# A change to a kernel

A Trainium2 kernel in raw Bass. Each change is traced through the code before it is run; then its result is given, and at the end why.

## The inputs

From the reference program:

~~~python
D_MODEL = 2048
BATCH = 1
SEQ = 512
DEPTH = 1
DEC_BATCH = 8
DEC_SEQ = 1
PAST_LEN = 512
PAGE_SIZE = 128
ATTN_HEADS = 8
ATTN_HEAD_DIM = 128
IDX_HEADS = 16
IDX_HEAD_DIM = 64
TOPK_MAX = 256
Q_BLOCK = 128
RET_HEADS = 8
RET_DK = 128
RET_DV = 128
RET_CHUNK = 128
ROPE_BASE = 10000.0
D_FF = 4 * D_MODEL
EPS = 1e-6
MIX_WIDTH = ATTN_HEADS * ATTN_HEAD_DIM + RET_HEADS * RET_DV
PROJ_SPLITS = (ATTN_HEADS * ATTN_HEAD_DIM, ATTN_HEAD_DIM, ATTN_HEAD_DIM,
               IDX_HEADS * IDX_HEAD_DIM, IDX_HEAD_DIM, IDX_HEADS,
               RET_HEADS * RET_DK, RET_HEADS * RET_DK, RET_HEADS * RET_DV, RET_HEADS * RET_DV)
PROJ_WIDTH = sum(PROJ_SPLITS)
kernel_name = 'dsa_retention_parallel_hybrid_step'
_drawn_inputs = setup_inputs
def setup_inputs(seed: int = 0) -> dict:
    key = jax.random.key(seed)
    ks = jax.random.split(key, 17)
    n_pages = PAST_LEN // PAGE_SIZE
    used = DEC_BATCH * n_pages
    n_pool = used + max(1, used // 4)
    f32 = jnp.float32
    gamma = 1.0 - jnp.exp2(-5.0 - jnp.arange(RET_HEADS, dtype=f32))
    ret_std = jnp.sqrt(1.0 / (1.0 - gamma ** 2)) * (RET_DK ** -0.5)
    page_table = jax.random.permutation(ks[6], n_pool)[:used].reshape(DEC_BATCH, n_pages).astype(jnp.int32)
    return {
        'x_prompt': jax.random.normal(ks[0], (BATCH, SEQ, D_MODEL), f32),
        'x_sample': jax.random.normal(ks[1], (DEC_BATCH, DEC_SEQ, D_MODEL), f32),
        'cache_k': jax.random.normal(ks[2], (n_pool, PAGE_SIZE, ATTN_HEAD_DIM), f32),
        'cache_v': jax.random.normal(ks[3], (n_pool, PAGE_SIZE, ATTN_HEAD_DIM), f32),
        'cache_idx_k': jax.random.normal(ks[4], (n_pool, PAGE_SIZE, IDX_HEAD_DIM), f32),
        'state_ret': jax.random.normal(ks[5], (DEC_BATCH, RET_HEADS, RET_DK, RET_DV), f32) * ret_std[None, :, None, None],
        'page_table': page_table,
        'norm1_g': 1.0 + 0.02 * jax.random.normal(ks[7], (D_MODEL,), f32),
        'w_in': jax.random.normal(ks[8], (D_MODEL, PROJ_WIDTH), f32) * (D_MODEL ** -0.5),
        'idx_k_norm_g': 1.0 + 0.02 * jax.random.normal(ks[9], (IDX_HEAD_DIM,), f32),
        'idx_k_norm_b': 0.02 * jax.random.normal(ks[10], (IDX_HEAD_DIM,), f32),
        'w_out': jax.random.normal(ks[11], (MIX_WIDTH, D_MODEL), f32) * (MIX_WIDTH ** -0.5),
        'norm2_g': 1.0 + 0.02 * jax.random.normal(ks[12], (D_MODEL,), f32),
        'w_up': jax.random.normal(ks[13], (D_MODEL, D_FF), f32) * (D_MODEL ** -0.5),
        'w_down': jax.random.normal(ks[14], (D_FF, D_MODEL), f32) * (D_FF ** -0.5),
        'final_norm_g': 1.0 + 0.02 * jax.random.normal(ks[15], (D_MODEL,), f32),
    }
def setup_inputs(seed=0):
    import zlib
    import numpy as np
    out = dict(_drawn_inputs(seed))
    spreads = {}
    factors = {'norm2_g': 3.364, 'final_norm_g': 2.733}
    for name, (base, spread) in spreads.items():
        noise = np.random.default_rng([zlib.crc32(name.encode()), seed]).standard_normal(out[name].shape)
        drawn = base * np.exp(spread * noise) if base else spread * noise
        out[name] = __import__('jax').numpy.asarray(drawn.astype(out[name].dtype))
    for name, factor in factors.items():
        out[name] = (out[name] * factor).astype(out[name].dtype)
    return out
~~~

## The kernel

This version passes the check below. Parts that the changes do not touch are left out, as marked.

~~~python
from contextlib import ExitStack, contextmanager
import concourse.bass as bass
from concourse import mybir
P = 128
D = 2048
KT = D // P
NP_, NS = 512, 8
T = NP_ + NS
HT = T // 2
QB = NP_ // P
NH = 8
IH, ID = 16, 64
TOPK = 128
PAGES = 4
CL = PAGES * P
CW = CL + 2
# ... lines 17 to 19 left out
EPS = 1e-6
MASKED = -1e30
TAKEN = -3.0e38
OFF_QA, OFF_KA, OFF_VA, OFF_QI = 0, 1024, 1152, 1280
OFF_KI, OFF_QR, OFF_KR, OFF_VR, OFF_GR = 2304, 2384, 3408, 4432, 5456
KIWI = ID + IH
RING = 4
TILE_QI, TILE_QA, TILE_VA, TILE_HEAD, TILE_OUT, TILE_MLP = 2, 10, 18, 19, 51, 67
TAKEN0 = 2
UNITS = 2 * TILE_MLP + NCHUNK * (2 * CH + KT)
LAST_TILE, LAST_UNIT = TILE_MLP + 24 * (NCHUNK - 1), UNITS - 2 * CH - KT
# ... lines 31 to 36 left out
def unit_of(tile):
    return 2 * tile
class Chain:
    def __init__(self, eng, sem):
        self.eng, self.sem, self.n, self.at = eng, sem, 0, 0
    def __call__(self, ins):
# ... lines 43 to 48 stand in the diff
        with self.eng.Fori(0, count) as i:
            self.at, self.n = at + i * per, n
            yield i
            assert self.n - n == per, f"{self.n - n} steps in a round, not {per}"
        self.at, self.n = at, n + count * per
def build(nc, x_prompt, x_sample, cache_k, cache_v, cache_idx_k, state_ret, page_table, norm1_g, w_in,
          idx_k_norm_g, idx_k_norm_b, w_out, norm2_g, w_up, w_down, final_norm_g, shapes_const, rotary, decay,
          y_p, y_s, k_p, v_p, ik_p, rs_p, k_s, v_s, ik_s, rs_s):
    ctx = ExitStack()
    with ctx:
        BASE = 16512
        def at(name, offset, shape, dt=F32):
            return nc.alloc_sbuf_tensor_at(name, shape, dt, offset=BASE + offset)
        def sem(name):
            return ctx.enter_context(nc.semaphore(name))
        a_hi = at("a_hi", 0, [P, KT, T], F32R)
# ... lines 65 to 72 left out
        x_in = at("x_in", M0, [P, QB, D])
        kpages = at("kpages", M0, [P, NS * PAGES, P])
        vpages = at("vpages", M0 + 16640, [P, NS * PAGES, P])
        R0 = 140800
        xr = at("xr", R0, [P, KT, T])
        qi = at("qi", R0, [P, 8, T])
        qa = at("qa", R0 + 16640, [P, NH, T])
        ipages = at("ipages", R0 + 16640, [P, NS * PAGES, ID])
# ... lines 81 to 99 left out
        for name, shape, dt, nbytes in (
                ("const", [P, 368], F32, 1472), ("ones", [P, P], F32, 512), ("gcol", [P, 48], F32, 192),
                ("rb", [P, T], F32, 2080), ("kt", [P, T], F32, 2080), ("vtok", [P, QB, P], F32, 2048),
                ("vs", [NS, P], F32, 512), ("kit", [P, T], F32, 2080), ("wi", [P, 5, IH], F32, 320),
                ("am", [P, QB - 1, NP_], BF16, 3072), ("st", [P, 96], F32, 384), ("pt_i", [1, 32], I32, 128)):
# ... lines 105 to 108 left out
        const, ones, gcol, rb, kt, vtok, vs, kit, wi, am, st, pt_i = small.values()
        assert o <= 188960
        kit_o = at("kit_o", 174080 + AM_OFFSET, [P, NP_])
        cs = at("cs", 188960, [P, 2, T])
        H0 = 193120
        xs_in = at("xs_in", H0, [NS, D])
        graw = at("graw", H0 + 8192, [48, P])
        lng = at("lng", H0 + 8704, [P, 2, ID])
        rdiag = at("rdiag", H0 + 11296, [P, 5, P])
# ... lines 118 to 120 left out
        kiwi = at("kiwi", H0 + 11296, [KIWI, T])
# ... lines 122 to 124 left out
        score = at("score", H0, [P, QB - 1, NP_])
        score_s = at("score_s", H0 + 6144, [NS, CW])
# ... lines 127 to 150 left out
        ident, cmask = const[:, 0:P], const[:, P:2 * P]
        zeta, gamma = const[:, 256:288].rearrange("p (k h) -> p k h", h=NH), const[:, 288:296]
        expand, fold = const[0:NS, 296:360], const[0:64, 360:368]
        g1, g2, gf = gcol[:, 0:16], gcol[:, 16:32], gcol[:, 32:48]
        G = ctx.enter_context(nc.psum_tensor("product", [P, 4, 512], F32))
        B = ctx.enter_context(nc.psum_tensor("banks", [P, 4, 512], F32))
        def pair(p, rows=P):
            return G[0:rows, 2 * p:2 * p + 2, 0:HT]
        def halves(x):
            return x.rearrange("p (a b) -> p a b", a=2)
        def one(i):
            return bass.ds(i, 1)
        def row(x, i):
            return x[:, one(i), :].rearrange("p o n -> p (o n)")
        QOFF = [0, 128, 384, 768]
        KOFF = [0, 512, 896, 1152]
        xt_dram = nc.dram_tensor("x_transposed", (P, KT * T), F32).ap()
        s_raw = [sem(f"weights_loaded_{u}") for u in range(2)]
# ... lines 169 to 179 stand in the diff
        (s_pi, s_pk, s_pv, s_qis, s_st, s_sk, s_ss, s_sr, s_sw, s_scs, s_ams, s_qam, s_at, s_ak, s_aq, s_ax,
         s_nms, s_exps, s_ps, s_dg, s_apt, s_so) = (
            sem(n) for n in (
                "ipages_loaded", "kpages_loaded", "vpages_loaded", "sample_iq", "ipages_turned", "sample_ik",
                "sample_dots", "sample_relu", "sample_weighed", "sample_scores", "sample_mask", "sample_q",
                "kpages_turned", "sample_k", "sample_qk", "mask_spread", "sample_max", "sample_exp", "sample_p",
                "own_diag", "sample_p_turned", "sample_o"))
        (s_qc, s_swap, s_rq, s_rk, s_xp, s_xd, s_nm, s_exp, s_pn, s_dh, s_rs, s_rst, s_rso, s_rv, s_vbd, s_sq,
         s_th, s_hs, s_head) = (
            sem(n) for n in (
# ... lines 190 to 193 left out
        (s_t1h, s_t1p, s_t1, s_xb, s_n2, s_n2m, s_n2v, s_n2s, s_rb2, s_t2h, s_t2, s_b, s_nf, s_nfm, s_nfv, s_nfs, s_yt,
         s_yx, s_ye, s_out, s_rn, s_chain) = (
            sem(n) for n in (
# ... lines 197 to 199 left out
        s_fin = [sem("rows_scaled_vector"), sem("rows_scaled_scalar")]
        block = ctx.enter_context(nc.Block())
        @block.sync
        def _(sp):
            def load_unit(slot, n, src, cols=P):
                if not isinstance(n, int) or n >= 2:
                    sp.wait_ge(s_lo, n - 1)
# ... lines 207 to 235 stand in the diff
            load_unit(0, unit_of(TILE_VA), rows(w_in, 0, OFF_VA))
            load_unit(1, unit_of(TILE_VA) + 1, rows(w_in, 1, OFF_VA))
            with sp.Fori(0, NH) as i:
                for u in range(8):
                    off = (OFF_VR, OFF_QR, OFF_KR, OFF_GR)[u // 2]
                    load_unit(u % 2, unit_of(TILE_HEAD) + 8 * i + u, rows(w_in, u % 2, off + P * i))
                    if u == 4:
                        sp.wait_ge(s_head, i + 1)
                        sp.dma_start(dh[:, :], decay[one(i), :, :].rearrange("a p n -> (a p) n")).then_inc(s_dh, 16)
                        sp.wait_ge(s_rso, 16 * i + 16)
                        sp.dma_start(rs[:, :, :], state_ret[:, one(i), :, :].rearrange("b a d e -> d (b a) e")
                                     ).then_inc(s_rs, 16)
            with sp.Fori(0, KT // 2) as i:
# ... lines 249 to 259 left out
            sp.wait_ge(s_kvo, 64)
            sp.wait_ge(s_rst, 16 * NH + 16)
            sp.wait_ge(s_rso, 16 * NH + 16)
            for n, (s, count, tb, half) in enumerate(PIECES):
                sp.wait_ge(s_fin[s], count)
                cols = slice(half * D // 2, (half + 1) * D // 2)
                sp.dma_start(y_p[0, tb * P:(tb + 1) * P, cols], out_t[:, tb, cols]).then_inc(s_out, 16)
            sp.wait_ge(s_fin[1], ACT_PIECES + 1)
            sp.dma_start(y_s.rearrange("b o d -> (b o) d"), out_s[:, :]).then_inc(s_out, 16)
            sp.wait_ge(s_out, 16 * (2 * QB + 1))
        @block.gpsimd
        def _(pool):
# ... lines 272 to 278 left out
            def low_units(first, last):
                with pool.Fori(0, (last - first) // RING) as i:
                    for u in range(RING):
                        slot, raw = (first + u) % RING, u % 2
                        pool.wait_ge(s_hi, first + 4 * i + u + 1)
                        pool.wait_ge(s_raw[raw], 16 * (2 * i + (first + u) // 2 + 1))
# ... lines 285 to 293 left out
        def _(pe):
            def unit(n, slot, hi, lo, out, first, last, k0=0, cols=P, ready=None, ready_at=0):
                pe.wait_ge(s_lo, n + 1)
                for k in range(8):
                    if ready is not None:
                        if ready is s_t1:
                            pe.wait_ge(*((s_t1p, k0 + k + 1) if k0 + k < NH else (s_t1, k0 + k + 1 - NH)))
                        else:
                            pe.wait_ge(ready, ready_at + k0 + k + 1)
                    for part, (w, a) in enumerate(((w_hi, hi), (w_hi, lo), (w_lo, hi))):
                        for half in range(2):
                            last_mm = nc.tensor.matmul(
                                out[:, half, :], w[:, slot, k, 0:cols], a[:, k0 + k, half * HT:(half + 1) * HT],
                                start=(first and k == 0 and part == 0), stop=(last and k == 7 and part == 2))
                return last_mm
            def tile(m, m_static, n, base_unit, cols=P, ready=None, between=None):
                out = pair(m_static % 2)[0:cols]
                if m_static >= 2:
                    pe.wait_ge(s_evac, m - 1)
                a = unit(n, base_unit % RING, a_hi, a_lo, out, True, False, 0, cols, ready)
                a.then_inc(s_used, 1)
                if between:
                    between()
                b = unit(n + 1, (base_unit + 1) % RING, a_hi, a_lo, out, False, True, 8, cols, ready)
                b.then_inc(s_used, 1)
            def turn(out, x, n):
                return nc.tensor.transpose(out, x, ident[0:n, 0:n])
# ... lines 321 to 345 stand in the diff
                    last = turn(B[:, b, tb * rows_:(tb + 1) * rows_], src[:, tb * P:(tb + 1) * P], rows_)
                last.then_inc(s_y, 1)
                turn(B[0:NS, b + 1, 0:rows_], src[:, NP_:T], rows_).then_inc(s_y, 1)
            def turn_kiwi():
                pe.wait_ge(s_rbd, 1)
                turn_tokens(1, kiwi, KIWI, 1, 0)
            def turn_index_keys():
                pe.wait_ge(s_ln, 1)
                pe.wait_ge(s_yd, 4)
                for tb in range(QB):
                    last = turn(B[:, 0, tb * P:(tb + 1) * P], ki_dup[:, tb, :], P)
                last.then_inc(s_kit, 1)
                turn(B[:, 1, 0:NS], ki_dup[0:NS, 4, :], NS)
# ... lines 359 to 367 stand in the diff
                         unit_of(TILE_QI + 2 + u))
            qi_tile(6)
# ... lines 370 to 377 stand in the diff
                        pe.wait_ge(s_evac, TILE_QA)
                    mm(B[:, j % 4, 0:P * (b + 1)], qi[:, h // 2, b * P:(b + 1) * P],
                       (kit, kit_o)[h % 2][:, 0:P * (b + 1)]).then_inc(s_is, 1)
                    j += 1
            pe.wait_ge(s_pi, 16 * NS * PAGES)
            pe.wait_ge(s_qis, 1)
            for step in range(NS + 2):
                if step < NS:
                    if step >= 2:
                        pe.wait_ge(s_sk, step - 1)
                    for g in range(0, PAGES, 2):
                        last = turn(G[:, step % 2, g // 2 * P:(g // 2 + 1) * P],
                                    ipages[:, PAGES * step + g:PAGES * step + g + 2, :].rearrange("p a d -> p (a d)"), P)
# ... lines 391 to 406 left out
            pe.wait_ge(s_pk, 16 * NS * PAGES)
# ... lines 408 to 429 left out
            def turn_sample_probs():
# ... lines 431 to 435 left out
                mm(B[0:NS, 1, 0:64], fold, diag_s[:, :]).then_inc(s_apt, 1)
            tile(TILE_VA, TILE_VA, unit_of(TILE_VA), unit_of(TILE_VA), between=turn_sample_probs)
            pe.wait_ge(s_xd, TAKEN0)
            pe.wait_ge(s_pv, 16 * NS * PAGES)
# ... lines 440 to 445 left out
            mm(B[:, 1, 0:64], vs[:, :], pown_s[:, :]).then_inc(s_so, 1)
            with pe.Fori(0, NH) as i:
# ... lines 448 to 454 left out
                def values_and_scores():
# ... lines 456 to 461 left out
                    turn(B[0:NS, fill(1), 0:P], rv[:, NP_:T], P).then_inc(s_xp, 1)
# ... lines 463 to 466 left out
                def output_and_decay():
# ... lines 468 to 481 left out
                    turn(B[0:NS, fill(16), 0:P], rk[:, NP_:T], P).then_inc(s_xp, 1)
# ... lines 483 to 494 left out
                for j in range(2):
                    x = fill(17 + j)
                    pe.wait_ge(s_xd, e0 + TAKEN0 + 17)
                    mm(B[:, x, :], ks_tok[:, :], vbd[:, 4 * j:4 * j + 4, :]).then_inc(s_xp, 1)
# ... lines 499 to 512 left out
                for n, cols in enumerate((slice(0, NP_), slice(NP_, T))):
                    pe.wait_ge(s_sq, 2 * i + 1 + n)
                    mm(B[:, fill(22 + n), 0:cols.stop - cols.start], ones[:, :], rv[:, cols]).then_inc(s_xp, 1)
# ... lines 516 to 519 left out
            pe.wait_ge(s_n2, KT + 1)
# ... lines 521 to 527 left out
            def down(m0, n0, ready_at, t, u):
                pe.wait_ge(s_evac, m0 + CH + t - 1)
                unit(n0 + 16 + t, (unit_of(TILE_MLP) + u) % RING, b_hi, b_lo, pair((TILE_MLP + u) % 2), True, True,
                     ready=s_b, ready_at=ready_at).then_inc(s_used, 1)
            def turn_rows(f):
# ... lines 533 to 538 left out
                turn(B[0:NS, b + 1, 0:P], yt[:, f % 2, NP_:T], P).then_inc(s_yx, 1)
# ... lines 540 to 557 left out
            turn_rows(KT - 1)
        @block.scalar
        def _(act):
            def high(n, slot, raw, cols=P, first=False):
                act.wait_ge(s_raw[raw], 16 * (n // 2 + 1) if isinstance(n, int) else n)
                if not first:
                    act.wait_ge(s_used, n - 3)
                nc.scalar.copy(w_hi[:, slot, :, 0:cols], w_raw[:, raw, :, 0:cols]).then_inc(s_hi, 1)
            def high_at(base, four_i, u):
                act.wait_ge(s_raw[u % 2], 8 * four_i + 16 * ((base + u) // 2 + 1))
                act.wait_ge(s_used, four_i + base + u - 3)
# ... lines 569 to 606 stand in the diff
            act.wait_ge(s_lnv, 1)
            act_fn(st[:, 10:15], st[:, 5:10], ACT.Sqrt).then_inc(s_lns, 1)
            act.wait_ge(s_ln, 1)
            act.dma_start(ik_p[0].rearrange("(k p) d -> p k d", p=P), ki_dup[:, 0:QB, 0:ID]).then_inc(s_rst, 16)
# ... lines 611 to 620 stand in the diff
                    act_fn(relu_p[:, j % 2, 0:P * (b + 1)], B[:, j % 4, 0:P * (b + 1)], ACT.Relu).then_inc(s_rl, 1)
                    j += 1
            act.wait_ge(s_ss, NS)
# ... lines 624 to 632 stand in the diff
                    act.wait_ge(s_aq, b - 1)
                nc.scalar.copy(kt_b[:, b % 2, 0:CL], B[:, b % 2, :])
                nc.scalar.copy(kt_b[:, b % 2, CL:CL + 1], kt[:, NP_ + b:NP_ + b + 1]).then_inc(s_ak, 1)
            act.wait_ge(s_nms, 1)
            act_fn(p_s[:, :], p_s[:, :], ACT.Exp, bias=st[0:64, 42:43], accum_out=st[0:64, 43:44]).then_inc(s_exps, 1)
            for u in range(2):
                high(unit_of(TILE_HEAD) + 2 + u, (unit_of(TILE_HEAD) + 2 + u) % RING, u)
# ... lines 640 to 642 left out
            with act.Fori(0, NH) as i:
                base, i8 = unit_of(TILE_HEAD) + 4, 8 * i
# ... lines 645 to 652 left out
                for b in range(QB):
                    act.wait_ge(s_nm, 4 * i + b + 1)
                    n = slice(QOFF[b], QOFF[b] + P * (b + 1))
                    act_fn(p_h[:, n], p_h[:, n], ACT.Exp, bias=st[:, 25 + b:26 + b],
                           accum_out=st[:, 29 + b:30 + b]).then_inc(s_exp, 1)
# ... lines 658 to 668 left out
                act.wait_ge(s_evac, TILE_HEAD + 4 * i + 4)
                act_fn(t2[:, :], rg[:, :], ACT.Tanh, scale=0.5).then_inc(s_th, 1)
                act.wait_ge(s_xd, 24 * i + TAKEN0 + 20)
                act_fn(rv[:, 0:NP_], ro[:, 0:NP_], ACT.Square).then_inc(s_sq, 1)
                act.wait_ge(s_xd, 24 * i + TAKEN0 + 22)
                act_fn(rv[:, NP_:T], ro[:, NP_:T], ACT.Square).then_inc(s_sq, 1)
                act.dma_start(rs_p[0, one(i), :, :].rearrange("a d e -> (a d) e"), rst[:, :]).then_inc(s_rst, 16)
                act.dma_start(rs_s[:, one(i), :, :].rearrange("b a d e -> d (b a) e"), rs[:, :, :]).then_inc(s_rso, 16)
                act.wait_ge(s_xd, 24 * i + TAKEN0 + 24)
                act_fn(rk[:, :], rv[:, :], ACT.Sqrt).then_inc(s_hs, 1)
            act.wait_ge(s_used, unit_of(TILE_OUT))
            for k in range(KT):
                if k == KT - 1:
                    act.wait_ge(s_head, NH + 1)
                nc.scalar.copy(a_hi[:, k, :], mix[:, k, :]).then_inc(s_t1h, 1)
            act.dma_start(xr[:, :, :].rearrange("p k t -> p (k t)"), xt_dram).then_inc(s_xb, 16)
# ... lines 685 to 688 left out
            for k in range(KT):
                act_fn(a_hi[:, k, :], xr[:, k, :], ACT.Identity, scale=g2[:, k:k + 1]).then_inc(s_t2h, 1)
            act.wait_ge(s_n2v, 1)
            act_fn(ny[:, :], nv[:, :], ACT.Sqrt).then_inc(s_n2s, 1)
            first, last_down = unit_of(TILE_MLP) + 4, UNITS - KT
# ... lines 694 to 696 left out
            def rows_of(f):
# ... lines 698 to 700 left out
                nc.scalar.copy(out_s[:, f * P:(f + 1) * P], B[0:NS, b + 1, 0:P]).then_inc(s_ye, 1)
# ... lines 702 to 705 left out
            for f in range(KT - 5, KT):
                if f == KT - 1:
                    act.wait_ge(s_nfv, 1)
                    act_fn(st[:, 75:80], st[:, 70:75], ACT.Sqrt).then_inc(s_nfs, 1)
                rows_of(f)
            act.wait_ge(s_rn, 1)
            act.wait_ge(s_ye, KT)
            for s, _, tb, half in PIECES:
                if s == 1:
                    x = out_t[:, tb, half * D // 2:(half + 1) * D // 2]
                    act_fn(x, x, ACT.Identity, scale=st[:, 75 + tb:76 + tb]).then_inc(s_fin[1], 1)
            act_fn(out_s[:, :], out_s[:, :], ACT.Identity, scale=st[0:NS, 79:80]).then_inc(s_fin[1], 1)
        @block.vector
        def _(dve):
            v = nc.vector
            step = Chain(dve, s_chain)
            def newton(y, var, t):
                step(v.reciprocal(y, y))
                step(v.tensor_tensor(t, var, y, ALU.mult))
                step(v.tensor_tensor(t, t, y, ALU.mult))
                step(v.tensor_scalar(t, t, -0.5, 1.5, ALU.mult, ALU.add))
# ... lines 727 to 742 stand in the diff
            for tb in range(5):
                last = v.tensor_scalar(rdiag[:, tb, :], ident, st[:, 10 + tb:11 + tb], None, ALU.mult)
            last.then_inc(s_diag, 1)
            dve.wait_ge(s_rbm, 1)
# ... lines 747 to 764 stand in the diff
            dve.wait_ge(s_y, 4)
            v.tensor_copy(ki5[0:NS, 4, :], B[0:NS, 1, 0:KIWI]).then_inc(s_yd, 1)
            dve.wait_ge(s_yd, 4)
            dve.wait_ge(s_lng, 32)
            ki, mu, var, y5, t5 = ki5[:, :, 0:ID], st[:, 20:25], st[:, 5:10], st[:, 10:15], st[:, 15:20]
            def spread(x):
                return x.unsqueeze(2).to_broadcast([P, 5, ID])
            def per_column(x):
                return x.unsqueeze(1).to_broadcast([P, 5, ID])
            wscale = IH ** -0.5 * ID ** -0.5
            step(v.tensor_scalar(wi[:, :, :], ki5[:, :, ID:KIWI], wscale, None, ALU.mult))
            step(v.tensor_tensor(zw[:, :, :], wi[0:NS, 4, :].unsqueeze(1).to_broadcast([NS, NS, IH]),
                                 ident[0:NS, 0:NS].unsqueeze(2).to_broadcast([NS, NS, IH]), ALU.mult))
# ... lines 778 to 782 left out
            step(v.tensor_scalar(var, var, 1.0 / ID, EPS, ALU.mult, ALU.add))
# ... lines 784 to 788 left out
            step(v.tensor_tensor(xc[:, :, :], xc[:, :, :], per_column(lng[:, 0, :]), ALU.mult))
            dve.wait_ge(s_spill, 16)
            v.tensor_tensor(ki_dup[:, :, 0:ID], xc[:, :, :], per_column(lng[:, 1, :]), ALU.add)
            v.tensor_tensor(ki_dup[:, :, ID:2 * ID], xc[:, :, :], per_column(lng[:, 1, :]), ALU.add).then_inc(s_ln, 1)
            dve.wait_ge(s_ln, 1)
            v.memset(kit[ID:P, :], 0.0)
            v.memset(kit_o[0:ID, :], 0.0)
# ... lines 796 to 805 stand in the diff
                    scaled(halves(row(qi, t)), TILE_QI + t, (TILE_QI + u) % 2)
            qi_taken(6)
            dve.wait_ge(s_kit, 2)
            v.tensor_copy(kit[0:ID, 0:NP_], B[0:ID, 0, :])
            v.tensor_copy(kit_o[ID:P, :], B[ID:P, 0, :]).then_inc(s_kitd, 1)
            v.tensor_copy(wis[:, :], B[:, 1, NS:2 * NS])
            v.tensor_copy(kit[0:ID, NP_:T], B[0:ID, 1, 0:NS]).then_inc(s_kitd, 1)
            qi_taken(7)
            dve.wait_ge(s_evac, TILE_QA)
            q4 = qis[:, :].rearrange("p (b x) -> p b x", x=144)[:, :, 0:IH].rearrange("p b (t two) -> p t b two", two=2)
            for rows_ in (slice(0, ID), slice(ID, P)):
                v.tensor_copy(q4[rows_, :, :, 0], qi[0:ID, :, NP_:T])
                last = v.tensor_copy(q4[rows_, :, :, 1], qi[ID:P, :, NP_:T])
# ... lines 819 to 841 stand in the diff
                    dve.wait_ge(s_ss, b - 1)
# ... lines 843 to 848 stand in the diff
            v.tensor_copy(score_s[:, CL:CL + 1], B[0:NS, 0, 256:257])
            for half in range(2):
                last = v.tensor_copy(score_s[:, 0:CL].rearrange("b (j two n) -> b two j n", two=2, n=P)[:, half],
                                     B[0:NS, half, 0:256].rearrange("b (j n) -> b j n", n=P))
            last.then_inc(s_scs, 1)
            dve.wait_ge(s_scs, 1)
# ... lines 855 to 873 stand in the diff
            v.tensor_copy(qam[:, :].rearrange("p (b x) -> p b x", x=72)[:, :, 0:NH],
                          qa[:, :, NP_:T].rearrange("p h b -> p b h")).then_inc(s_qam, 1)
            v.tensor_scalar(score_s[:, :], score_s[:, :], TAKEN, MASKED, ALU.not_equal, ALU.mult).then_inc(s_ams, 1)
            for b in range(1, QB):
                n = P * (b + 1)
                last = v.tensor_scalar(am[:, b - 1, 0:n], score[:, b - 1, 0:n], TAKEN, MASKED, ALU.not_equal, ALU.mult)
            step(last)
            scale = P ** -0.5
            dve.wait_ge(s_ax, 1)
            step(v.tensor_copy(halves(am_s[:, :]), G[0:64, 2:4, 0:257]))
            dve.wait_ge(s_aq, NS)
            step(v.scalar_tensor_tensor(out=halves(p_s[:, :]), in0=B[0:64, 2:4, 0:257], scalar=scale,
                                        in1=halves(am_s[:, :]), op0=ALU.mult, op1=ALU.add))
            v.tensor_reduce(st[0:64, 42:43], p_s[:, :], X, ALU.max, negate=True).then_inc(s_nms, 1)
            dve.wait_ge(s_exps, 1)
            step(v.reciprocal(st[0:64, 44:45], st[0:64, 43:44]))
            v.tensor_scalar(p_s[:, :], p_s[:, :], st[0:64, 44:45], None, ALU.mult).then_inc(s_ps, 1)
# ... lines 891 to 904 left out
            v.tensor_tensor(mix[:, 0:NH, NP_:T], o_own, mix[:, 0:NH, NP_:T], ALU.add).then_inc(s_head, 1)
            with step.loop(NH, 12) as i:
# ... lines 907 to 910 left out
                def rotate(out, m, p, s_out, nth, c):
                    dve.wait_ge(s_used, 2 * m + 2)
                    dve.wait_ge(s_swap, 2 * i + nth)
# ... lines 914 to 918 left out
                    v.tensor_tensor(out, out, t2[:, :], ALU.add).then_inc(s_out, 1)
# ... lines 920 to 925 left out
                for b in range(QB):
                    n = slice(QOFF[b], QOFF[b] + P * (b + 1))
                    x = full(2 + b)
                    v.scalar_tensor_tensor(out=p_h[:, n], in0=B[:, x, 0:P * (b + 1)], scalar=scale,
                                           in1=cmask if b == 0 else am[:, b - 1, 0:P * (b + 1)],
                                           op0=ALU.mult, op1=ALU.add).then_inc(s_xd, 1)
                    dve.wait_ge(s_xd, e0 + TAKEN0 + b + 3)
                    v.tensor_reduce(st[:, 25 + b:26 + b], p_h[:, n], X, ALU.max, negate=True).then_inc(s_nm, 1)
# ... lines 934 to 951 left out
                v.tensor_tensor(ktok[:, :, :], B[:, full(15), :].rearrange("p (k d) -> p k d", d=P),
                                st[:, 37:41].unsqueeze(2).to_broadcast([P, QB, P]), ALU.mult).then_inc(s_xd, 1)
                v.tensor_copy(ks_tok[:, :], B[0:NS, full(16), 0:P]).then_inc(s_xd, 1)
                v.tensor_tensor(vbd[:, :, :], vs_tok[:, :].unsqueeze(1).to_broadcast([NS, NS, P]),
                                ident[0:NS, 0:NS].unsqueeze(2).to_broadcast([NS, NS, P]), ALU.mult).then_inc(s_vbd, 1)
                scaled(halves(rg[:, :]), m0 + 3, (TILE_HEAD + 1) % 2)
                dve.wait_ge(s_rs, 16 * i + 16)
                for j in range(2):
                    r4 = rs[:, 4 * j:4 * j + 4, :]
                    v.scalar_tensor_tensor(out=r4, in0=r4, scalar=st[:, 41:42],
                                           in1=B[:, full(17 + j), :].rearrange("p (b e) -> p b e", e=P),
                                           op0=ALU.mult, op1=ALU.add).then_inc(s_xd, 1)
# ... lines 964 to 966 left out
                for n, cols in enumerate((slice(0, NP_), slice(NP_, T))):
                    v.tensor_scalar(rv[:, cols], B[:, full(22 + n), 0:cols.stop - cols.start], 1.0 / P, EPS,
                                    ALU.mult, ALU.add).then_inc(s_xd, 1)
# ... lines 970 to 983 left out
            with step.loop(KT // 2, 2) as i:
                for u in range(2):
# ... lines 986 to 989 left out
                    v.tensor_tensor(halves(xt), pair((TILE_OUT + u) % 2), halves(xt), ALU.add).then_inc(s_evac, 1)
# ... lines 991 to 993 left out
                    v.tensor_tensor(ssum[:, :], ssum[:, :], sq[:, :], ALU.add).then_inc(s_n2, 1)
            def inverse_rms(s_m, s_v, s_s, between=None):
                dve.wait_ge(s_m, 1)
                v.tensor_scalar(halves(nv[:, :]), B[:, 0:2, 0:HT], 1.0 / D, EPS, ALU.mult, ALU.add).then_inc(s_v, 1)
# ... lines 998 to 1009 left out
            def hidden(m0, n0):
                with step.loop(CH // 2, 4) as i:
                    for u in range(2):
                        t = 2 * i + u
                        dve.wait_ge(s_used, n0 + 4 * i + 2 * u + 2)
                        v.scalar_tensor_tensor(out=halves(u1[:, :]), in0=pair((TILE_MLP + u) % 2), scalar=0.0,
                                               in1=halves(rb[:, :]), op0=ALU.max, op1=ALU.mult).then_inc(s_evac, 1)
# ... lines 1017 to 1021 left out
            def add_down(n0, t, u, xt):
                dve.wait_ge(s_used, n0 + 16 + t + 1)
                v.tensor_tensor(halves(xt), pair((TILE_MLP + u) % 2), halves(xt), ALU.add).then_inc(s_evac, 1)
# ... lines 1025 to 1050 left out
            v.tensor_scalar(st[0:NS, 74:75], G[0:NS, 2, 4:5], 1.0 / D, EPS, ALU.mult, ALU.add).then_inc(s_nfv, 1)
            dve.wait_ge(s_nfs, 1)
            newton(st[:, 75:80], st[:, 70:75], st[:, 80:85])
            v.tensor_copy(st[:, 85:86], st[:, 75:76]).then_inc(s_rn, 1)
            dve.wait_ge(s_ye, KT)
            for s, _, tb, half in PIECES:
                if s == 0:
                    x = out_t[:, tb, half * D // 2:(half + 1) * D // 2]
                    v.tensor_scalar(x, x, st[:, 75 + tb:76 + tb], None, ALU.mult).then_inc(s_fin[0], 1)
# ... lines 1060 to 1063 left out
def shape_constants():
# ... lines 1065 to 1067 left out
    const = np.zeros((P, 368), np.float32)
# ... lines 1069 to 1081 left out
    rotary = np.stack([np.concatenate([cos, cos]), np.concatenate([-sin, sin])], axis=1).astype(np.float32)
# ... lines 1083 to 1095 left out
        args.append(nc.dram_tensor(name, a.shape, _mybir.dt.from_np(a.dtype), kind="ExternalInput").ap())
    for i, shape in enumerate(_OUTS):
# ... lines 1098 to 1101 left out
~~~

## The check

Each version is built for the chip and then run in the instruction-level simulator with its race detector on. The run must end, and the outputs must be finite and agree with the reference within bounds. A version can fail by a data race, a semaphore race, a deadlock, NaN or inf, wrong values, a read of memory that it has not written, or a refusal by the build. The simulator fills memory that was never written with NaN and refuses most reads of bytes that still belong to an earlier tile. The race detector takes semaphore waits and drains, with what follows from them, as order. Queue order serves between TensorE's matmuls and transposes, except in the row-tile case below; on another engine it does not order a compute instruction's write after an earlier compute instruction's read, whatever the distance. It also counts as data races, when nothing orders them, two engines on one PSUM bank and 32-partition quadrant, reads included; two matmuls from different row tiles of one tiling mode into one bank and quadrant; and two Pool instructions in which different Q7 cores both read or both write the same 16 partitions, the cores being counted from each operand's start partition. A wait on an engine's compute instruction covers its earlier compute instructions. Most reads of SBUF or PSUM bytes last written under another tensor's name are refused, padding included.

## Change 1, to the kernel above

~~~diff
--- before.py
+++ after.py
@@ -43,6 +43,12 @@
         ins.then_inc(self.sem, 1)
         self.n += 1
         self.eng.wait_ge(self.sem, self.at + self.n)
+    def mark(self, ins):
+        ins.then_inc(self.sem, 1)
+        self.n += 1
+        return self.n
+    def wait(self, n):
+        self.eng.wait_ge(self.sem, self.at + n)
     @contextmanager
     def loop(self, count, per):
         at, n = self.at, self.n
@@ -169,11 +175,11 @@
         s_hi, s_lo, s_used = sem("weights_hi"), sem("weights_lo"), sem("weights_used")
         s_evac = sem("tile_taken")
         s_x = [sem(f"x_loaded_{u}") for u in range(5)]
-        (s_cst, s_rot, s_gr, s_lng, s_pt, s_set, s_ssq, s_gt, s_gc, s_xt, s_xr, s_a0, s_spill, s_var, s_sqrt,
+        (s_cst, s_rot, s_gr, s_lng, s_pt, s_set, s_ssq, s_gt, s_gc, s_xt, s_xr, s_a0h, s_a0, s_spill, s_var, s_sqrt,
          s_diag, s_rbm, s_rbd, s_y, s_yd, s_kvo, s_lnv, s_lns, s_ln, s_kit, s_kitd, s_is, s_rl, s_ic) = (
             sem(n) for n in (
                 "consts_loaded", "rotary_loaded", "gains_loaded", "ln_loaded", "pages_listed", "set_up",
-                "squares_summed", "gains_turned", "gains_ready", "x_turned", "xr_ready", "a0_ready", "x_spilled",
+                "squares_summed", "gains_turned", "gains_ready", "x_turned", "xr_ready", "a0_hi", "a0_ready", "x_spilled",
                 "var_ready", "sqrt_ready", "diag_ready", "rms_spread", "rms_ready", "kv_turned", "kv_taken",
                 "kv_stored", "ln_var", "ln_sqrt", "ln_done", "kit_turned", "kit_ready",
                 "index_dots", "index_relu", "index_added"))
@@ -207,29 +213,36 @@
                 sp.dma_start(w_raw[:, slot, :, 0:cols], src.rearrange("(k p) c -> p k c", p=P)).then_inc(s_raw[slot], 16)
             def rows(w, half, col, cols=P):
                 return w[half * 1024:half * 1024 + 1024, bass.ds(col, cols)]
+            sp.dma_start(const[:, :], shapes_const).then_inc(s_cst, 16)
+            sp.dma_start(xs_in[:, :], x_sample.rearrange("b o d -> (b o) d")).then_inc(s_x[4], 16)
+            for tb in range(QB):
+                if tb == QB - 1:
+                    load_unit(0, 0, rows(w_in, 0, OFF_KA))
+                sp.dma_start(x_in[:, tb, :], x_prompt[0, tb * P:(tb + 1) * P, :]).then_inc(s_x[tb], 16)
+            load_unit(1, 1, rows(w_in, 1, OFF_KA))
             sp.dma_start(pt_i[:, :], page_table.rearrange("b j -> (b j)")[None, :]).then_inc(s_pt, 16)
-            for tb in range(QB):
-                sp.dma_start(x_in[:, tb, :], x_prompt[0, tb * P:(tb + 1) * P, :]).then_inc(s_x[tb], 16)
-            sp.dma_start(xs_in[:, :], x_sample.rearrange("b o d -> (b o) d")).then_inc(s_x[4], 16)
-            load_unit(0, 0, rows(w_in, 0, OFF_KA))
-            load_unit(1, 1, rows(w_in, 1, OFF_KA))
-            sp.wait_ge(s_xr, KT)
-            sp.dma_start(xt_dram, xr[:, :, :].rearrange("p k t -> p (k t)")).then_inc(s_spill, 16)
             load_unit(0, 2, rows(w_in, 0, OFF_KI, KIWI), KIWI)
             load_unit(1, 3, rows(w_in, 1, OFF_KI, KIWI), KIWI)
             sp.wait_ge(s_pt, 16)
+            def qi_unit(i, u):
+                load_unit(u % 2, unit_of(TILE_QI) + 4 * i + u, rows(w_in, u % 2, OFF_QI + 256 * i + P * (u // 2)))
+            def load_pages(j):
+                page = sp.value_load(pt_i[0:1, one(j)])
+                for dst, cache, s in ((ipages, cache_idx_k, s_pi), (kpages, cache_k, s_pk), (vpages, cache_v, s_pv)):
+                    sp.dma_start(dst[:, one(j), :], cache[one(page), :, :].rearrange("a p d -> p a d")).then_inc(s, 16)
+            qi_unit(0, 0)
+            qi_unit(0, 1)
             sp.wait_ge(s_spill, 16)
             sp.wait_ge(s_a0, KT)
-            with sp.Fori(0, 4) as i:
+            qi_unit(0, 2)
+            qi_unit(0, 3)
+            with sp.Fori(1, 4) as i:
                 for u in range(4):
-                    load_unit(u % 2, unit_of(TILE_QI) + 4 * i + u, rows(w_in, u % 2, OFF_QI + 256 * i + P * (u // 2)))
-                    for v in range(2):
-                        j = 8 * i + 2 * u + v
-                        page = sp.value_load(pt_i[0:1, one(j)])
-                        for dst, cache, s in ((ipages, cache_idx_k, s_pi), (kpages, cache_k, s_pk),
-                                              (vpages, cache_v, s_pv)):
-                            sp.dma_start(dst[:, one(j), :], cache[one(page), :, :].rearrange("a p d -> p a d")
-                                         ).then_inc(s, 16)
+                    qi_unit(i, u)
+                    for v in range(3 if u < 2 else 2):
+                        load_pages(10 * i + (0, 3, 6, 8)[u] + v - 10)
+            for j in range(30, 32):
+                load_pages(j)
             with sp.Fori(0, 4) as i:
                 for u in range(4):
                     load_unit(u % 2, unit_of(TILE_QA) + 4 * i + u, rows(w_in, u % 2, OFF_QA + 256 * i + P * (u // 2)))
@@ -321,25 +334,26 @@
             def mm(out, lhsT, rhs, start=True, stop=True):
                 return nc.tensor.matmul(out, lhsT, rhs, start=start, stop=stop, skip_group_check=True)
             pe.wait_ge(s_cst, 16)
+            pe.wait_ge(s_x[4], 16)
+            for f in range(KT):
+                last = turn(G[:, 0, f * NS:(f + 1) * NS], xs_in[:, f * P:(f + 1) * P], NS)
+            last.then_inc(s_xt, 1)
             pe.wait_ge(s_gr, 48)
-            turn(B[:, 3, 0:48], graw[:, :], 48).then_inc(s_gt, 1)
-            for tb in range(5):
+            turn(G[:, 1, 0:48], graw[:, :], 48).then_inc(s_gt, 1)
+            for tb in range(QB):
                 pe.wait_ge(s_x[tb], 16)
-            for f in range(KT):
-                b = 2 * (f % 2)
-                if f == 1:
-                    pe.wait_ge(s_gc, 1)
-                if f >= 2:
-                    pe.wait_ge(s_xr, f - 1)
+                for q in range(4):
+                    if tb:
+                        pe.wait_ge(s_xr, 4 * tb + q - 2)
+                    for r in range(4):
+                        last = turn(B[:, q, r * P:(r + 1) * P], x_in[:, tb, (4 * q + r) * P:(4 * q + r + 1) * P], P)
+                    last.then_inc(s_xt, 1)
+            tile(0, 0, 0, 0, ready=s_a0)
+            def spread_rms():
+                pe.wait_ge(s_diag, 1)
                 for tb in range(QB):
-                    turn(B[:, b, tb * P:(tb + 1) * P], x_in[:, tb, f * P:(f + 1) * P], P)
-                turn(B[:, b + 1, 0:NS], xs_in[:, f * P:(f + 1) * P], NS).then_inc(s_xt, 1)
-            tile(0, 0, 0, 0, ready=s_a0)
-            pe.wait_ge(s_xr, KT)
-            pe.wait_ge(s_diag, 1)
-            for tb in range(QB):
-                mm(B[:, 0, tb * P:(tb + 1) * P], ones[:, :], rdiag[:, tb, :])
-            mm(B[:, 1, 0:NS], ones[0:NS, :], rdiag[0:NS, 4, 0:NS]).then_inc(s_rbm, 1)
+                    mm(B[:, 0, tb * P:(tb + 1) * P], ones[:, :], rdiag[:, tb, :])
+                mm(B[:, 1, 0:NS], ones[0:NS, :], rdiag[0:NS, 4, 0:NS]).then_inc(s_rbm, 1)
             def turn_tokens(nth, src, rows_, m, b):
                 pe.wait_ge(s_evac, m + 1)
                 for tb in range(QB):
@@ -359,9 +373,9 @@
                 turn(B[:, 1, NS:2 * NS], zw[:, :, :].rearrange("b c h -> b (c h)"), NS).then_inc(s_kit, 1)
             def qi_tile(t, **kw):
                 tile(TILE_QI + t, TILE_QI + t, unit_of(TILE_QI + t), unit_of(TILE_QI + t), **kw)
-            tile(1, 1, 2, 2, KIWI, between=lambda: turn_tokens(0, kt, P, 0, 2))
-            qi_tile(0, between=turn_kiwi)
-            qi_tile(1)
+            tile(1, 1, 2, 2, KIWI, between=spread_rms)
+            qi_tile(0, between=lambda: turn_tokens(0, kt, P, 0, 2))
+            qi_tile(1, between=turn_kiwi)
             with pe.Fori(0, 2) as i:
                 for u in range(2):
                     tile(TILE_QI + 2 + 2 * i + u, TILE_QI + 2 + u, unit_of(TILE_QI + 2) + 4 * i + 2 * u,
@@ -370,8 +384,8 @@
             qi_tile(7, between=turn_index_keys)
             pe.wait_ge(s_kitd, 2)
             j = 0
-            for b in range(1, QB):
-                for h in range(IH):
+            for h in range(IH):
+                for b in range(1, QB):
                     if j >= 4:
                         pe.wait_ge(s_rl, j - 3)
                     if b == 1 and h == IH - 2:
@@ -569,38 +583,36 @@
                 nc.scalar.copy(w_hi[:, (base + u) % RING, :, :], w_raw[:, u % 2, :, :]).then_inc(s_hi, 1)
             def act_fn(out, in_, fn, **kw):
                 return nc.scalar.activation(out, in_, fn, **kw)
-            act.dma_start(const[:, :], shapes_const).then_inc(s_cst, 16)
             for n, g in enumerate((norm1_g, norm2_g, final_norm_g)):
                 act.dma_start(graw[16 * n:16 * n + 16, :], g.rearrange("(k p) -> k p", p=P)).then_inc(s_gr, 16)
-            act.dma_start(cs[:, :, :], rotary).then_inc(s_rot, 16)
-            for n, g in enumerate((idx_k_norm_g, idx_k_norm_b)):
-                act.dma_start(lng[:, n, :], g[None, :].to_broadcast([P, ID])).then_inc(s_lng, 16)
             act.wait_ge(s_set, 1)
-            for tb in range(5):
+            for nth, tb in enumerate((4, 0, 1, 2, 3)):
                 act.wait_ge(s_x[tb], 16)
-                if tb:
-                    act.wait_ge(s_ssq, tb)
-                if tb < QB:
-                    sqs = act_fn(G[:, :, :].rearrange("p a b -> p (a b)"), x_in[:, tb, :], ACT.Square,
-                                 accum_out=st[:, tb:tb + 1])
-                else:
-                    sqs = act_fn(G[0:NS, :, :].rearrange("p a b -> p (a b)"), xs_in[:, :], ACT.Square,
-                                 accum_out=st[0:NS, 4:5])
-                sqs.then_inc(s_ssq, 1)
+                n = NS if tb == 4 else P
+                for half in range(2):
+                    if nth or half:
+                        act.wait_ge(s_ssq, 2 * nth + half)
+                    x = (xs_in[:, :] if tb == 4 else x_in[:, tb, :])[:, half * 1024:(half + 1) * 1024]
+                    act_fn(G[0:n, 2:4, :].rearrange("p a b -> p (a b)"), x, ACT.Square,
+                           accum_out=st[0:n, 5 * half + tb:5 * half + tb + 1]).then_inc(s_ssq, 1)
+                if tb == 2:
+                    high(0, 0, 0, first=True)
+            act.wait_ge(s_gc, 1)
             for f in range(KT):
-                if f == 8:
-                    high(0, 0, 0, first=True)
+                if f == 4:
                     high(1, 1, 1, first=True)
-                b = 2 * (f % 2)
-                act.wait_ge(s_xt, f + 1)
-                nc.scalar.copy(xr[:, f, 0:NP_], B[:, b, :])
-                nc.scalar.copy(xr[:, f, NP_:T], B[:, b + 1, 0:NS]).then_inc(s_xr, 1)
+                act.wait_ge(s_xr, 4 * (QB - 1) + f // 4 + 2)
+                act_fn(a_hi[:, f, :], xr[:, f, :], ACT.Identity, scale=g1[:, f:f + 1]).then_inc(s_a0h, 1)
+            act.dma_start(xt_dram, xr[:, :, :].rearrange("p k t -> p (k t)")).then_inc(s_spill, 16)
             high(2, 2, 0, KIWI, first=True)
             high(3, 3, 1, KIWI, first=True)
             act.wait_ge(s_var, 1)
             act_fn(st[:, 10:15], st[:, 5:10], ACT.Sqrt).then_inc(s_sqrt, 1)
-            high(4, 0, 0)
-            high(5, 1, 1)
+            act.dma_start(cs[:, :, :], rotary).then_inc(s_rot, 16)
+            for n, g in enumerate((idx_k_norm_g, idx_k_norm_b)):
+                act.dma_start(lng[:, n, :], g[None, :].to_broadcast([P, ID])).then_inc(s_lng, 16)
+            for n in range(4, 8):
+                high(n, n % RING, n % 2)
             act.wait_ge(s_yd, 2)
             act.dma_start(k_p[0].rearrange("(k p) d -> p k d", p=P), kout[:, :, :]).then_inc(s_kvo, 16)
             act.dma_start(k_s.rearrange("b o d -> (b o) d"), kout_s[:, :]).then_inc(s_kvo, 16)
@@ -611,10 +623,10 @@
             act.dma_start(ik_s.rearrange("b o d -> (b o) d"), ki_dup[0:NS, 4, 0:ID]).then_inc(s_rso, 16)
             with act.Fori(0, 4) as i:
                 for u in range(4):
-                    high_at(unit_of(TILE_QI) + 2, 4 * i, u)
+                    high_at(unit_of(TILE_QI) + 4, 4 * i, u)
             j = 0
-            for b in range(1, QB):
-                for h in range(IH):
+            for h in range(IH):
+                for b in range(1, QB):
                     act.wait_ge(s_is, j + 1)
                     if j >= 2:
                         act.wait_ge(s_ic, j - 1)
@@ -624,9 +636,7 @@
             act_fn(relu_s[:, :, :], G[:, 2:4, 0:257], ACT.Relu).then_inc(s_sr, 1)
             with act.Fori(0, 4) as i:
                 for u in range(4):
-                    high_at(unit_of(TILE_QA) + 2, 4 * i, u)
-            for u in range(2):
-                high(unit_of(TILE_HEAD) + u, (unit_of(TILE_HEAD) + u) % RING, u)
+                    high_at(unit_of(TILE_QA) + 4, 4 * i, u)
             for b in range(NS):
                 act.wait_ge(s_at, b + 1)
                 if b >= 2:
@@ -727,16 +737,23 @@
                 step(v.tensor_tensor(y, y, t, ALU.mult))
             step(v.memset(ones[:, :], 1.0))
             v.memset(st[:, :], 1.0).then_inc(s_set, 1)
+            dve.wait_ge(s_xt, 1)
+            v.tensor_copy(xr[:, :, NP_:T], G[:, 0, 0:KT * NS].rearrange("p (f n) -> p f n", n=NS)).then_inc(s_xr, 1)
             dve.wait_ge(s_gt, 1)
-            v.tensor_copy(gcol[:, :], B[:, 3, 0:48]).then_inc(s_gc, 1)
+            v.tensor_copy(gcol[:, :], G[:, 1, 0:48]).then_inc(s_gc, 1)
+            for tb in range(QB):
+                for q in range(4):
+                    dve.wait_ge(s_xt, 4 * tb + q + 2)
+                    v.tensor_copy(xr[:, 4 * q:4 * q + 4, tb * P:(tb + 1) * P],
+                                  B[:, q, :].rearrange("p (f n) -> p f n", n=P)).then_inc(s_xr, 1)
             dve.wait_ge(s_gc, 1)
             for f in range(KT):
-                dve.wait_ge(s_xr, f + 1)
-                step(v.tensor_scalar(a_hi[:, f, :], xr[:, f, :], g1[:, f:f + 1], None, ALU.mult))
+                dve.wait_ge(s_a0h, f + 1)
                 v.scalar_tensor_tensor(out=a_lo[:, f, :], in0=xr[:, f, :], scalar=g1[:, f:f + 1],
                                        in1=a_hi[:, f, :].bitcast(F32), op0=ALU.mult, op1=ALU.subtract).then_inc(s_a0, 1)
-            dve.wait_ge(s_ssq, 5)
-            v.tensor_scalar(st[:, 5:10], st[:, 0:5], 1.0 / D, EPS, ALU.mult, ALU.add).then_inc(s_var, 1)
+            dve.wait_ge(s_ssq, 10)
+            step(v.tensor_tensor(st[:, 5:10], st[:, 0:5], st[:, 5:10], ALU.add))
+            v.tensor_scalar(st[:, 5:10], st[:, 5:10], 1.0 / D, EPS, ALU.mult, ALU.add).then_inc(s_var, 1)
             dve.wait_ge(s_sqrt, 1)
             newton(st[:, 10:15], st[:, 5:10], st[:, 15:20])
             dve.wait_ge(s_cst, 16)
@@ -747,18 +764,19 @@
             v.tensor_copy(rb[:, 0:NP_], B[:, 0, :])
             v.tensor_copy(rb[:, NP_:T], B[:, 1, 0:NS]).then_inc(s_rbd, 1)
             dve.wait_ge(s_rbd, 1)
-            dve.wait_ge(s_rot, 16)
-            for n in range(2):
-                step(v.tensor_tensor(cs[:, n, :], cs[:, n, :], rb[:, :], ALU.mult))
             def scaled(out, m, p, rows_=P):
                 dve.wait_ge(s_used, 2 * m + 2)
                 v.tensor_tensor(out, pair(p, rows_), halves(rb[0:rows_, :]), ALU.mult).then_inc(s_evac, 1)
             scaled(halves(kt[:, :]), 0, 0)
+            scaled(halves(kiwi[:, :]), 1, 1, KIWI)
             dve.wait_ge(s_y, 1)
             v.tensor_copy(kout[:, :, :], B[:, 2, :].rearrange("p (k d) -> p k d", d=P)).then_inc(s_yd, 1)
             dve.wait_ge(s_y, 2)
             v.tensor_copy(kout_s[:, :], B[0:NS, 3, 0:P]).then_inc(s_yd, 1)
-            scaled(halves(kiwi[:, :]), 1, 1, KIWI)
+            def qi_taken(t):
+                scaled(halves(qi[:, t, :]), TILE_QI + t, (TILE_QI + t) % 2)
+            dve.wait_ge(s_spill, 16)
+            qi_taken(0)
             step(v.memset(ki5[:, 4, :], 0.0))
             dve.wait_ge(s_y, 3)
             v.tensor_copy(ki5[:, 0:QB, :], B[:, 0, 0:QB * KIWI].rearrange("p (k d) -> p k d", d=KIWI)).then_inc(s_yd, 1)
@@ -796,10 +814,10 @@
             v.memset(qam[:, :], 0.0)
             v.memset(kis[:, :, :, :], 0.0)
             step(v.memset(qis[:, :], 0.0))
-            def qi_taken(t):
-                scaled(halves(qi[:, t, :]), TILE_QI + t, (TILE_QI + t) % 2)
-            qi_taken(0)
             qi_taken(1)
+            dve.wait_ge(s_rot, 16)
+            for n in range(2):
+                step(v.tensor_tensor(cs[:, n, :], cs[:, n, :], rb[:, :], ALU.mult))
             with dve.Fori(0, 2) as i:
                 for u in range(2):
                     t = 2 + 2 * i + u
@@ -819,23 +837,20 @@
             last.then_inc(s_qis, 1)
             dve.wait_ge(s_kvo, 32)
             j = 0
-            for b in range(1, QB):
-                n = P * (b + 1)
-                for h in range(IH):
+            for h in range(IH):
+                for b in range(1, QB):
+                    n = P * (b + 1)
                     dve.wait_ge(s_rl, j + 1)
                     if h == 0:
                         ins = v.tensor_scalar(score[:, b - 1, 0:n], relu_p[:, j % 2, 0:n], wi[:, b, h:h + 1], None,
                                               ALU.mult)
                     else:
-                        dve.wait_ge(s_ic, j)
+                        dve.wait_ge(s_ic, j - 2)
                         ins = v.scalar_tensor_tensor(out=score[:, b - 1, 0:n], in0=relu_p[:, j % 2, 0:n],
                                                      scalar=wi[:, b, h:h + 1], in1=score[:, b - 1, 0:n],
                                                      op0=ALU.mult, op1=ALU.add)
                     ins.then_inc(s_ic, 1)
                     j += 1
-                dve.wait_ge(s_ic, j)
-                diag = score[:, b - 1, b * P:(b + 1) * P]
-                step(v.tensor_tensor(diag, diag, cmask, ALU.add))
             for b in range(NS):
                 dve.wait_ge(s_st, b + 1)
                 if b >= 2:
@@ -843,6 +858,11 @@
                 v.tensor_copy(kis[0:ID, b % 2, 0, 0:256], G[0:ID, b % 2, 0:256])
                 v.tensor_copy(kis[ID:P, b % 2, 1, 0:256], G[ID:P, b % 2, 0:256])
                 v.tensor_copy(kis[0:ID, b % 2, 0, 256:257], kit[0:ID, NP_ + b:NP_ + b + 1]).then_inc(s_sk, 1)
+            dve.wait_ge(s_ic, j)
+            for b in range(1, QB):
+                diag = score[:, b - 1, b * P:(b + 1) * P]
+                last = v.tensor_tensor(diag, diag, cmask, ALU.add)
+            step(last)
             dve.wait_ge(s_sw, 1)
             v.memset(kt_b[:, :, CL + 1:CW], 0.0)
             v.memset(score_s[:, CL + 1:CW], MASKED)
@@ -855,19 +875,25 @@
             dve.wait_ge(s_rst, 16)
             dve.wait_ge(s_rso, 16)
             with step.loop(4, 4 * 4 * 2) as i:
-                def take(scores, n_rows):
-                    for _ in range(TOPK // 8 // 4):
-                        m8 = st[0:n_rows, 48:56]
-                        step(v.max(m8, scores))
-                        v.tensor_copy(st[:, 65:66], st[:, 64:65])
-                        step(v.match_replace(scores, m8, scores, TAKEN))
-                        v.tensor_copy(st[:, 65:66], st[:, 64:65])
+                def take(*blocks):
+                    at0 = None
+                    for r in range(TOPK // 8 // 4 * 2):
+                        for n, scores in enumerate(blocks):
+                            m8 = st[0:scores.shape[0], (48, 56)[n]:(48, 56)[n] + 8]
+                            if r:
+                                step.wait(at0 + n)
+                                v.tensor_copy(st[:, 65:66], st[:, 64:65])
+                            at = step.mark(v.match_replace(scores, m8, scores, TAKEN) if r % 2 else v.max(m8, scores))
+                            if n == 0:
+                                first = at
+                        at0 = first
+                    step.wait(at)
+                    v.tensor_copy(st[:, 65:66], st[:, 64:65])
                 for u in range(2):
-                    take(score[:, 2 * u, 0:256 * (u + 1)], P)
                     if u == 0:
-                        take(score[:, 1, 0:3 * P], P)
+                        take(score[:, 0, 0:2 * P], score[:, 1, 0:3 * P])
                     else:
-                        take(score_s[:, :], NS)
+                        take(score[:, 2, :], score_s[:, :])
                     t = 2 * i + u
                     scaled(halves(row(qa, t)), TILE_QA + t, (TILE_QA + u) % 2)
             dve.wait_ge(s_evac, TILE_VA)
~~~

### Trace

1. Hunks in order.
- `Chain` gains `mark` and `wait`.
- New semaphore `s_a0h`.
- SP: const and x loads are reordered, `pt_i` moves, units 4 and 5 load before the spill wait, and page loads start at i=1.
- PE: sample x and gains turn into G banks 0 and 1, prompt x into B banks 0-3. `spread_rms`, the kt turn and the kiwi turn each move one tile later. The index loop becomes h outer, b inner.
- ACT: squares in halves into G banks 2-3, a_hi written here, the spill issued here, cs/lng loads later, units 4-7 raised early, loop bases +4.
- DVE: copies xr from PSUM, sums `st[:,0:5]` and `st[:,5:10]`. kiwi and qi 0 are taken earlier, cs is scaled later, score accumulates h outer, diagonals come later, and `take` interleaves two blocks using `st[:,48:56]` and `st[:,56:64]`.

2. x turning. `s_xt` is 1 after the sample, then 4tb+q+2; DVE waits for `4 * tb + q + 2`. `s_xr` is likewise 4tb+q+2. PE rewrites bank q at tb=1, q=0 after `s_xr` 2, which is the copy of tb=0, q=0. At tb=3, q=3 it waits 13 = 4·2+3+2. The last value is 17, and ACT at f=15 waits 12+3+2=17. The view `(f n)` matches columns r·128. Closed.

3. G banks. Do the squares meet PE writes? Squares use banks 2-3, the early turns 0-1. Tile 0 rewrites 0-1 after `s_a0`, whose chain passes both DVE copies (`s_xr`, `s_gc`). Tile 1 uses 2-3 after `s_lo` 3, which follows `s_hi` 3 on ACT, behind the squares. Square waits run 1..9 for ten increments. `st[0:n, 5 * half + tb]` fills columns 0-9; rows 8+ of columns 4 and 9 hold 1.0 from the memset. DVE waits 10. Closed.

4. a_hi and a_lo. ACT waits `s_gc` and `s_xr`, DVE waits `s_a0h` f+1, PE waits `s_a0`. Identity with a per-partition scale into a_hi is a form the kernel already uses for g2. Does qi 0 overwrite xr too soon? The ACT reads are covered by `s_a0h` 16, the DMA read by `dve.wait_ge(s_spill, 16)`, and DVE's own reads by the later `step` on the variance. The pages over x_in and xr wait for `s_spill` and `s_a0` 16, and that chain also covers the squares and turns. Closed.

5. Weights. Units 0,1,2,3 are raised, then 4..7, needing `s_used` 1,2,3,4. Unit 7's wait needs tile 1 whole, hence `s_diag`. That follows `s_sqrt`, issued before this loop. Raw load 6 needs `s_lo` 5 and the spill; both come from earlier ACT work. The first loop covers 8..23. Unit 23 needs `s_used` 20, so qi tile 7 must finish. Its needs are `s_evac` 8, `s_ln` and `s_yd` 4, all from DVE without further ACT work. The second loop covers 24..39, and 40, 41 follow. The removed raises of 38 and 39 are included. No cycle.

6. Pages: i=1 gives 0-2, 3-5, 6-7, 8-9; i=2 gives 10-19; i=3 gives 20-29; then 30, 31. Total 32, matching the 512 waits. `pt_i` is waited on through `s_pt`. Closed.

7. Moved turns. `s_evac` counts kt 1, kiwi 2, qi0 3. The kt turn waits 1 inside qi tile 0; the kiwi turn waits 2 inside qi tile 1. B banks 0-1 are rewritten after `s_rbd`, banks 2-3 after the x copies. kiwi overlays rdiag, which PE has read by `s_rbm`. Before ki work, DVE waits for qi tile 0 (`s_used` 6), whose unit 5 was already raised. cs and lng loads are issued before ACT waits on `s_yd`, and DVE waits for `s_rot` and `s_lng`. Closed.

8. Index loop. All three engines use the same h, b order. PE waits for qi 7 at h=14, b=1, the first use. The score of the same b was written at j-3, and `s_ic` ≥ j-2 covers it: j=3 waits 1, j=24 waits 22, j=47 waits 45. relu_p is guarded by j-1. The diagonals wait for 48, and the last is stepped. Closed.

9. `take`, counts. `TOPK // 8 // 4 * 2` is 8, with two blocks: 16 marks, 32 per trip, equal to `per`. Four trips give 16 rounds of eight, 128 values. With marks 1..16, r=1 waits 1 then 2, r=2 waits 3 then 4, and r=7 waits 13 then 14. Each match_replace follows its own max, each max its own match_replace. `m8` and the score blocks are disjoint and ordered.

10. `take`, the filler. `v.tensor_copy(st[:, 65:66], st[:, 64:65])` writes one column each time. Are successive writes ordered? Formerly each pair had a full `step` between, whose wait covered the earlier copy. Now: wait 1, copy A, match_replace (mark 3), wait 2, copy B, match_replace (mark 4), wait 3, copy C. Copy A stands after mark 2, so wait 2 does not cover it, and copy B writes the same bytes unwaited. Copy C's wait 3 covers A but not B. A middle case: at r=4, n=1 the wait is 8, while the previous copy stands behind mark 8 and ahead of mark 9. The final `step.wait(at)` comes too late for these pairs.

11. Does queue order help? Both are Vector instructions, and the detector takes semaphore waits and drains as order, granting queue order to TensorE. The Trainium skill (VectorE: DVE Perf Modes) warns that the pipeline drain is not a data-visibility fence. It reports that one intervening op cures a stale read, which is a read case; for two writes the Trainium skill does not say. The kernel itself waits on `s_ssq` between discarded Square outputs that share a PSUM range, the same write-after-write kind. The values written are equal, so no number would change; only the race report is at stake.

12. Weighing. Counts, bank ownership, overlays and progress close. The remaining fault is the pair of unordered writes to `st[:, 65:66]`, on every trip of `take`. Strictly by waits it is a data race; a detector that lets an intervening Vector instruction order two writes would let it pass. The forecast is a data race in the first interleaved `take`, with real doubt.

Verdict before the run: it fails with a data race (chance of passing: 45 in 100).

### Result

The version failed with a data race.

~~~text
RaceCondition: Single-core race (core 0)
WRITE(st_91) without proper synchronization with prior op WRITE(st_91) which is DVE instruction #181, but this WRITE is only synchronized with DVE instructions through #180.
Prior Instruction I-6347 : DVE TensorCopy wait:S[vector_step]>=R[DVE_tmp_6344] out=[dt.float32@st_91_set+65:[[96, 128], [1, 1]]] in=[dt.float32@st_91_set+64:[[96, 128], [1, 1]]] 
Current Instruction I-6352 : DVE TensorCopy wait:S[vector_step]>=R[DVE_tmp_6349] out=[dt.float32@st_91_set+65:[[96, 128], [1, 1]]] in=[dt.float32@st_91_set+64:[[96, 128], [1, 1]]] 
~~~

## Trying a fix

Step 10 found this fault: the message's instructions 6347 and 6352 are its copies A and B, both writing column 65 of `st`. The wait before B covers DVE instructions only through #180, and A is #181. Each block needs its own filler column.

~~~diff
--- before.py
+++ after.py
@@ -883,5 +883,5 @@
                             if r:
                                 step.wait(at0 + n)
-                                v.tensor_copy(st[:, 65:66], st[:, 64:65])
+                                v.tensor_copy(st[:, 65 + n:66 + n], st[:, 64:65])
                             at = step.mark(v.match_replace(scores, m8, scores, TAKEN) if r % 2 else v.max(m8, scores))
                             if n == 0:
~~~

A block's filler stands before that block's mark, and its next filler waits for exactly that mark. The closing copy to column 65 follows the wait for the last mark, which covers both columns. The next call starts behind it. No count changes. Column 66 is in no printed line and is likely free. The remaining risk is a left-out use of it, or a later fault that this race hid. Chance of passing: 84 in 100.

The patched version passed the check.

The run confirms that separate filler columns clear the race and that no other fault shows in the check; it was not run on a chip. The patch cures the fault, adds no wait, and gives up no overlap or part of the change, only one more column. "Column 66 is in no printed line" is false: `v.memset(st[:, :], 1.0)` writes it at setup. "Each block needs its own filler column" overstates: waiting for the newest mark before each copy would also order them. That column 66 is free guesses at left-out lines.

## Why change 1 failed

The deciding rule, that two Vector writes to the same bytes are ordered by a covering wait or a drain, comes from the check's text and the message. Before the change a full `step` stood between two copies, and its wait covered the earlier one. On a chip no wrong value is likely (not run): both copies write column 64's value, and no printed line reads column 65.

The trace in hindsight. The forecast was right, and step 10 decided it. Recounted: 8 rounds of two blocks give 16 marks per `take`, 32 per trip; r=4 waits 7 and then 8, and the 8 for n=1 is the one that step 10 gives. The result settles step 11's doubt: an intervening Vector instruction does not order the two writes for the detector. Step 11's remark that the values are equal rests on printed lines only, as parts of the vector program are left out. The closures in steps 2 to 9 fit the patched version, which passed with those parts of the change in place.

To carry over. When one chain of stepped Vector instructions is interleaved into two with lagging waits, recheck every unmarked helper write between them: the wait before its next write must be on a mark issued after its last one, or a drain must stand between the two, or each chain needs its own bytes.
